# A change to a kernel

A Trainium2 kernel in Tile. Each change is traced through the code before it is run; then its result is given, and at the end why.

## The inputs

From the reference program:

~~~python
D_MODEL = 1024
BATCH = 1
SEQ = 256
DEPTH = 2
HEAD_DIM = 64
ROT_DIM = HEAD_DIM // 4
ROPE_THETA = 500000.0
EPS = 1e-6
Q_BLOCK = 128
A_HEADS = 4
IDX_HEADS = 8
IDX_DIM = 64
INDEX_TOPK = 256
B_HEADS = 4
MOBA_BLOCK = 256
MOBA_TOPK = 3
MOBA_Q_CHUNK = 16
C_HEADS = 4
C_VDIM = 2 * HEAD_DIM
D_FF = 2816
WIDTH_A = A_HEADS * HEAD_DIM
WIDTH_B = B_HEADS * HEAD_DIM
WIDTH_C = C_HEADS * C_VDIM
MIX_WIDTH = WIDTH_A + WIDTH_B + WIDTH_C
IN_SPLITS = (A_HEADS * HEAD_DIM, HEAD_DIM, HEAD_DIM, IDX_HEADS * IDX_DIM, IDX_DIM, IDX_HEADS,
             B_HEADS * HEAD_DIM, B_HEADS * HEAD_DIM, B_HEADS * HEAD_DIM,
             C_HEADS * 2 * HEAD_DIM, C_HEADS * 2 * HEAD_DIM, C_HEADS * C_VDIM,
             D_MODEL, D_MODEL, D_MODEL)
IN_WIDTH = sum(IN_SPLITS)
GDN_HEADS = 8
GDN_DK = 128
GDN_DV = 128
GDN_CONV = 4
CHUNK = 64
CNV_CH = 1024
CNV_K = 31
W_Q = GDN_HEADS * GDN_DK
W_K = GDN_HEADS * GDN_DK
W_V = GDN_HEADS * GDN_DV
W_Z = GDN_HEADS * GDN_DV
W_BETA = GDN_HEADS
def setup_inputs(seed=0):
    out = dict(first_inputs(seed))
    for name, value in second_inputs(seed + 1).items():
        if name != "x":
            out[name + "_2"] = value
    return out
def setup_inputs(seed=0):
    import zlib
    import numpy as np
    out = dict(_drawn_inputs(seed))
    spreads = {}
    factors = {'ffn1_norm_pre_2': 3.247,
     'ffn1_norm_post_2': 4.784,
     'mix_norm_post_2': 3.25,
     'gdn_norm_w_2': 11.846,
     'cnv_pw1_b_2': 4.087,
     'cnv_ln_g_2': 9.733,
     'cnv_ln_b_2': 4.214,
     'ffn2_norm_pre_2': 4.865,
     'ffn2_norm_post_2': 20.233,
     'cnv_b_o_2': 7.399}
    for name, (base, spread) in spreads.items():
        noise = np.random.default_rng([zlib.crc32(name.encode()), seed]).standard_normal(out[name].shape)
        drawn = base * np.exp(spread * noise) if base else spread * noise
        out[name] = __import__('jax').numpy.asarray(drawn.astype(out[name].dtype))
    for name, factor in factors.items():
        out[name] = (out[name] * factor).astype(out[name].dtype)
    return out
~~~

## The kernel

This version passes the check below. Parts that the changes do not touch are left out, as marked.

~~~python
import math
from contextlib import ExitStack
import numpy as np
import concourse.bass as bass
import concourse.tile as tile
from concourse import mybir
F32 = mybir.dt.float32
F32R = mybir.dt.float32r
I32 = mybir.dt.int32
AF = mybir.ActivationFunctionType
OP = mybir.AluOpType
PSUM = bass.MemoryType.PSUM
T = 256
# ... lines 14 to 16 left out
MF = 22
HOLD = 2
FIRST = 3
IN_SPLITS = (256, 64, 64, 512, 64, 8, 256, 256, 256, 512, 512, 512, 1024, 1024, 1024)
M1_UNITS = (384, 384, 200, 384, 384, 384, 384, 384, 384)
# ... lines 22 to 27 stand in the diff
    SLOTS = 9
    PIECE = 512
# ... lines 30 to 36 left out
    def _place(self, sizes):
        used, at = list(self.used), []
# ... lines 39 to 70 left out
            st = k.wst.tile([128, 2 * self.PIECE], F32, name="wst")
# ... lines 72 to 79 left out
        self.queue.append([(s, m) for s, m in zip(at, sizes)])
    def get(self):
        if not self.queue:
            self.pump(force=True)
        u = self.queue.pop(0)
        self.pump()
        return u
# ... lines 87 to 95 left out
class K:
    def __init__(self, tc, ctx, a):
        self.tc, self.nc, self.a = tc, tc.nc, a
        nc = self.nc
        self.per = ctx.enter_context(tc.tile_pool(name="per", bufs=1))
        self.wst = ctx.enter_context(tc.tile_pool(name="wst", bufs=3))
        self.sm = ctx.enter_context(tc.tile_pool(name="sm", bufs=4))
        self.wk = ctx.enter_context(tc.tile_pool(name="wk", bufs=1))
        self.pa = ctx.enter_context(tc.tile_pool(name="pa", bufs=4, space=PSUM))
        self.pg = ctx.enter_context(tc.tile_pool(name="pg", bufs=3, space=PSUM))
# ... lines 106 to 113 left out
        self.ident = self.cst[:, 0:128]
        self.vec = self.per.tile([128, a["vec"].shape[1]], F32, name="vec")
        nc.gpsimd.dma_start(out=self.vec, in_=a["vec"])
        self.ones = self.per.tile([128, 128], F32, name="ones")
        nc.vector.memset(self.ones, 1.0)
# ... lines 119 to 124 stand in the diff
    def k15(self, shape=(128, 384), dt=F32):
        return self.ph.tile(list(shape), dt, name="k15", bufs=7)
    def k2(self, shape=(128, 512), dt=F32):
        return self.wk.tile(list(shape), dt, name="k2", bufs=5)
# ... lines 129 to 134 stand in the diff
        nc, sm = self.nc, self.sm
        hv = sm.tile([128, n], F32, name="rs_h")
# ... lines 137 to 141 left out
        for _ in range(3):
            nc.vector.tensor_mul(a, out, out)
            nc.vector.tensor_mul(a, a, hv)
# ... lines 145 to 153 stand in the diff
        ps = self.pm.tile([128, 512], F32, name="pm")
# ... lines 155 to 161 stand in the diff
    class SumSq:
        def __init__(self, k):
            self.k, self.n = k, 0
            self.acc = k.k2()
        def add(self, pair):
# ... lines 167 to 172 left out
            sq = k.k2()
            nc.scalar.activation(sq, pair, AF.Square)
            self.last = sq
            if self.n < 4:
                nc.gpsimd.tensor_add(self.acc, self.acc, sq)
        def sums(self):
            k = self.k
            nc = k.nc
            ps = k.pm.tile([128, 512], F32, name="pm")
# ... lines 182 to 189 stand in the diff
        for i in range(2):
            c = 2 * j + i
            nc.scalar.activation(self.xh[j][:, i, :], self.x[j][:, i, :], AF.Copy, scale=g[:, c:c + 1])
            nc.vector.scalar_tensor_tensor(self.xl[j][:, i, :], self.x[j][:, i, :], g[:, c:c + 1],
                                           self.xh[j][:, i, :].bitcast(F32), op0=OP.mult, op1=OP.subtract)
# ... lines 195 to 213 left out
        self.rb = self.bcast_row(self.rc)
# ... lines 215 to 219 left out
        held = []
# ... lines 221 to 224 left out
            gu[m] = (wv, self.pg.tile([128, 2, T], F32, name="pg"), w)
# ... lines 226 to 312 left out
    def _post_norm(self, acc, fss, g, scale, next_g, rc=None):
        nc, sm = self.nc, self.sm
# ... lines 315 to 328 left out
        rb = self.bcast_row(rr)
# ... lines 330 to 340 left out
        nc, sm, per, a = self.nc, self.sm, self.per, self.a
# ... lines 342 to 386 left out
    def rope(self, v, kind):
        nc = self.nc
        H = v.shape[2]
# ... lines 390 to 397 left out
    def head_rstd(self, v):
        nc = self.nc
        H = v.shape[2]
        sq = self.ph.tile([128, 2, 6, 64], F32, name="tok", bufs=3)[:, :, :H, :]
        nc.gpsimd.tensor_mul(sq, v, v)
        ms = self.sm.tile([128, 2 * H], F32, name="hd_m")
        nc.vector.tensor_reduce(ms.rearrange("p (a h) -> p a h", a=2), sq, axis=mybir.AxisListType.X, op=OP.add)
# ... lines 405 to 408 left out
    def to_dims(self, src, scale=None):
# ... lines 410 to 416 stand in the diff
        else:
            nc.scalar.activation(out, ps[:, :T], AF.Copy, scale=scale)
        return out
# ... lines 420 to 427 stand in the diff
        P = self.k15()
# ... lines 429 to 437 left out
        for t in range(2):
            nc.scalar.activation(P[:, part[t]], P[:, part[t]], AF.Exp, bias=nb[:, t:t + 1], scale=sc[:, t:t + 1],
                                 accum_out=su[:, t:t + 1])
        nc.vector.reciprocal(rs, su)
        return P, rs, part
    def p_t(self, P):
# ... lines 444 to 450 stand in the diff
    def split(self, hi, lo, src, scale=None):
        nc = self.nc
        if scale is None:
            nc.scalar.activation(hi, src, AF.Copy)
            nc.vector.tensor_sub(lo, src, hi.bitcast(F32))
        else:
            nc.scalar.activation(hi, src, AF.Copy, scale=scale)
            nc.vector.scalar_tensor_tensor(lo, src, scale, hi.bitcast(F32), op0=OP.mult, op1=OP.subtract)
    def proj_tok(self, ns, first=False):
        W = self.W
        parts, views, ps = [], [], []
        for n in ns:
# ... lines 463 to 465 left out
            ps.append([self.pg.tile([128, 512], F32, name="pg") if len(ps) == 0 else
                       self.pa.tile([128, 512], F32, name="acc") for t in range(2)])
        def one(u, t, kk):
# ... lines 469 to 471 left out
            self.mm3r(ps[u][t][:, :ns[u]], (x[0][:, s], x[1][:, s]), (w[0][:, kk, :], w[1][:, kk, :]),
                      first=kk == 0, last=kk == 7)
# ... lines 474 to 478 left out
        for p in parts:
            W.free(p)
# ... lines 481 to 489 stand in the diff
    def _mixer1(self, l, next_g):
        nc, sm, W = self.nc, self.sm, self.W
# ... lines 492 to 495 left out
        def tok_of(ps, n):
            tk = self.ph.tile([128, 2, 6, 64], F32, name="tok", bufs=3)
            for t in range(2):
                nc.scalar.activation(tk[:, t].rearrange("p h d -> p (h d)")[:, :n], ps[t][:, :n], AF.Copy,
                                     scale=self.rc[:, t:t + 1])
# ... lines 501 to 551 left out
        bias = self.k15()
        for t in range(2):
            for _ in range(8):
# ... lines 555 to 557 left out
        nc.vector.tensor_scalar(bias, idx, -1.5e30, -1.0e30, op0=OP.is_gt, op1=OP.mult)
# ... lines 559 to 566 stand in the diff
            for t in range(2):
                nc.vector.tensor_scalar(P[:, part[t]], P[:, part[t]], rs[:, t:t + 1], None, op0=OP.mult)
            return self.p_t(P)
        def new_split():
            return (self.k1(dt=F32R), self.k1(dt=F32R))
        oa = []
        for h in range(4):
# ... lines 574 to 576 left out
            PT = normed(*self.softmax(ps, bias, sa[h // 2][:, :, h % 2]))
# ... lines 578 to 586 left out
        kb = [self.to_dims(pair(tk, 4), gq[:, 3:4])]
# ... lines 588 to 593 left out
        vb = []
# ... lines 595 to 606 left out
        pr = self.ph.tile([128, 2, 64], F32, name="lam_p", bufs=1)
# ... lines 608 to 639 left out
        vc = [[], []]
# ... lines 641 to 649 left out
        co = []
        css = sm.tile([128, 8], F32, name="css", bufs=2)
        for h in range(4):
            P = [self.softmax(self.scores(qc[h], kc[h], 64 * c), mask, sc[2 * h + c]) for c in range(2)]
            part = P[0][2]
            w1 = sm.tile([128, 2], F32, name="w1")
            nc.vector.tensor_scalar(w1, P[1][1], lam[:, 2:3], None, op0=OP.mult)
            p0, p1 = P[0][0], P[1][0]
            for t in range(2):
                nc.vector.tensor_scalar(p0[:, part[t]], p0[:, part[t]], P[0][1][:, t:t + 1], None, op0=OP.mult)
                nc.vector.scalar_tensor_tensor(p0[:, part[t]], p1[:, part[t]], w1[:, t:t + 1], p0[:, part[t]],
# ... lines 661 to 669 stand in the diff
            for t in range(2):
                nc.scalar.activation(sq[:, t, :], o[:, t, :], AF.Square, accum_out=css[:, 2 * h + t:2 * h + t + 1])
            co.append(o)
# ... lines 673 to 676 left out
        for h in range(4):
# ... lines 678 to 684 stand in the diff
            return [self.gate_pair(self.ph.tile([128, 2, T], F32, name="gt", bufs=8)) for _ in range(4)]
        def branch(o, kn, nd):
            for j in range(4):
                if j % (nd // 256) == 0:
                    p, = W.get()
                    w = [t.rearrange("p (k n) -> p k n", k=kn) for t in W.view(p)]
                ps = self.pg.tile([128, 2, T], F32, name="pg")
                for i in range(2):
                    c = (256 * j + 128 * i) % nd
                    for kk in range(kn):
                        self.mm3(ps[:, i, :], [t[:, kk, c:c + 128] for t in w], o[kk],
                                 first=kk == 0 and i == 0, last=kk == kn - 1)
# ... lines 697 to 699 left out
        ga, gb = gates(), gates()
        for j, ps in branch(oa, 2, 1024):
            nc.vector.scalar_tensor_tensor(ga[j], ga[j], 1.0, ps, op0=OP.add, op1=OP.mult)
        for j, ps in branch(ob, 2, 1024):
# ... lines 704 to 707 left out
        for j, ps in branch(oc, 4, 512):
            nc.vector.scalar_tensor_tensor(gc[j], gc[j], 1.0, ps, op0=OP.add, op1=OP.mult)
            nc.vector.tensor_add(ga[j], ga[j], gc[j])
            for i in range(2):
                m = (self.k1(dt=F32R), self.k1(dt=F32R))
                self.split(*m, ga[j][:, i, :])
                mh.append(m)
        self.start_norm()
# ... lines 716 to 721 stand in the diff
        ps = self.pg.tile([128, 2, T], F32, name="pg")
        for i in range(2):
# ... lines 724 to 733 stand in the diff
            us = []
            for j in js:
                p, = W.get()
                us.append((j, p, [t.rearrange("p (g k n) -> p g k n", g=2, k=8) for t in W.view(p)],
                           pool.tile([128, 2, T], F32, name="acc" if pool is self.pa else "pg")))
            for kp in range(4):
                for j, p, w, ps in us:
                    for i in range(2):
                        for kk in (2 * kp, 2 * kp + 1):
                            self.mm3(ps[:, i, :], [t[:, i, kk, :] for t in w], x(kk),
                                     first=kk == 0 and i == 0, last=kk == 7)
# ... lines 745 to 747 left out
    def m2_scalars(self, l):
        nc, sm, W, m2 = self.nc, self.sm, self.W, self.m2
        p, = W.get()
        w = [t.rearrange("p (k n) -> p k n", k=8) for t in W.view(p)]
        ps = self.pm.tile([128, 512], F32, name="pm")
        for kk in range(8):
            self.mm3(ps[0:16, 0:T], [t[:, kk, :] for t in w], self.xk(kk), first=kk == 0, last=kk == 7)
        W.free(p)
        lg = self.k1()
# ... lines 757 to 763 stand in the diff
        for t in range(2):
            r = self.rc[:, t:t + 1]
            nc.vector.tensor_scalar(be[:, t], p2[:, 16 * t:16 * t + 8], r, None, op0=OP.mult)
            nc.vector.tensor_scalar(a[:, t], p2[:, 16 * t + 8:16 * t + 16], r, None, op0=OP.mult)
        nc.scalar.activation(be, be, AF.Tanh, scale=0.5)
        nc.vector.tensor_scalar(be, be, 1.0, 0.5, op0=OP.add, op1=OP.mult)
# ... lines 770 to 784 left out
        p3 = self.pa.tile([128, 512], F32, name="acc")
# ... lines 786 to 795 stand in the diff
        nc.vector.tensor_mul(bE, be, eG)
        gb = sm.tile([128, 2, 2, 8], F32, name="gb", bufs=1)
        nc.vector.tensor_copy(gb[:, :, 0, :], G)
# ... lines 799 to 810 stand in the diff
        ps = [self.pg.tile([128, 2, T], F32, name="pg") for _ in range(2)]
        dst = [ps[0][:, 0, :], ps[0][:, 1, :], ps[1][:, 0, :]]
        for kp in range(4):
            for i in range(3):
# ... lines 815 to 822 stand in the diff
            nc.vector.tensor_mul(ci[:, 3:], dst[i], self.rb)
            y = self.k1()
            tap = lambda j: self.v(f"cw{l}{j}")[:, 8 * i + h:8 * i + h + 1]
            nc.scalar.activation(y, ci[:, 3:3 + T], AF.Copy, scale=tap(3))
            for j in range(3):
                nc.vector.scalar_tensor_tensor(y, ci[:, j:j + T], tap(j), y, op0=OP.mult, op1=OP.add)
            th = self.k1()
# ... lines 830 to 837 stand in the diff
        def pre():
            return self.pm.tile([128, 512], F32, name="pm")
        def two(ps):
            return ps[:, :T].rearrange("p (a b) -> p a b", a=2)
# ... lines 842 to 848 stand in the diff
        nc.scalar.activation(kn, two(pk), AF.Copy)
        scr = m2.tile([128, 128], F32, name="scr", bufs=1)
        for t in range(2):
            nc.scalar.activation(scr, kn[:, t], AF.Square, accum_out=ss[:, t:t + 1])
        nc.vector.tensor_scalar(ss, ss, 4.0e-6, None, op0=OP.add)
# ... lines 854 to 863 stand in the diff
        qd = m2.tile([128, T], F32, name="qd", bufs=3)
        cd = sm.tile([128, 4], F32, name="cd", bufs=6)
        for t in range(2):
            nc.vector.scalar_tensor_tensor(dT[:, t], pr[:, sl[t]], c["nG"][:, t, h:h + 1], up, op0=OP.add, op1=OP.add)
        nc.scalar.activation(qd, pr[:, 0:T], AF.Exp)
        nc.scalar.activation(dT, dT, AF.Exp)
# ... lines 870 to 904 stand in the diff
        dB, _, kb, _, vb, _, _, _ = parts
        sl = (slice(0, 128), slice(128, 256))
# ... lines 907 to 910 left out
        X, Y = m2.tile(BT, F32, name="X", bufs=2), m2.tile(BT, F32, name="Y", bufs=1)
        idb = self.ident[:, None, :].to_broadcast(BT)
        for lev in range(6):
            Bo = m2.tile(BT, F32, name="Bo", bufs=2)
            nc.gpsimd.tensor_mul(Bo, dB, self.lev[:, lev:lev + 1, :].to_broadcast(BT))
# ... lines 916 to 924 stand in the diff
                yield
# ... lines 926 to 938 stand in the diff
            yield
# ... lines 940 to 950 stand in the diff
    def scan(self, l, h, st, parts, u, wT):
        nc, m2 = self.nc, self.m2
        _, dT, _, kd, _, qd, cd, vT = parts
        def acc():
            return self.pa.tile([128, 512], F32, name="acc")
        S = [None]
        o = vT.rearrange("p (a b) -> p a b", a=2)
        po = None
        for i in range(4):
# ... lines 960 to 990 stand in the diff
        ps = self.pg.tile([128, 2, T], F32, name="pg")
        for i in range(2):
# ... lines 993 to 1007 stand in the diff
        tap = lambda i: self.v(f"dw{l}")[:, 31 * j + i:31 * j + i + 1]
        nc.scalar.activation(y, hp[:, 0:T], AF.Identity, scale=tap(0), bias=self.v(f"dwb{l}")[:, j:j + 1])
        for i in range(1, POOL_TAPS):
            t = self.m2h.tile([128, T], F32, name="cp", bufs=2)
            nc.scalar.activation(t, hp[:, i:i + T], AF.Copy, scale=tap(i))
            nc.gpsimd.tensor_add(y, y, t)
        for i in range(POOL_TAPS, 31):
            nc.vector.scalar_tensor_tensor(y, hp[:, i:i + T], tap(i), y, op0=OP.mult, op1=OP.add)
        return y
    def layernorm_silu(self, l, ys, out):
        nc, sm = self.nc, self.sm
        s = self.k1()
        nc.gpsimd.tensor_add(s, ys[0], ys[1])
# ... lines 1021 to 1027 stand in the diff
            if i == 0:
                nc.scalar.activation(q, y, AF.Square)
            else:
                t = self.k1()
                nc.scalar.activation(t, y, AF.Square)
# ... lines 1033 to 1039 stand in the diff
        self.rsqrt(r, v, 2)
# ... lines 1041 to 1055 stand in the diff
        self.m2h = ctx.enter_context(self.tc.tile_pool(name=f"m2h{l}", bufs=1))
        inner = ExitStack()
        self.m2 = inner.enter_context(self.tc.tile_pool(name=f"m2a{l}", bufs=1))
        st = dict(o=[], sq=sm.tile([128, 8, 2], F32, name="st_q", bufs=1), so=sm.tile([128, 8, 2], F32, name="st_o", bufs=1))
        self.hpwb = sm.tile([128, 16], F32, name="hpwb", bufs=1)
# ... lines 1061 to 1103 stand in the diff
        self.rsqrt(fo, sqf, 16)
        nc.vector.tensor_scalar(fo, fo, 128.0 ** -0.5, None, op0=OP.mult)
        nc.vector.scalar_tensor_tensor(sof, sof, 1.0 / 128.0, fo, op0=OP.mult, op1=OP.mult)
        nc.vector.tensor_mul(sof, sof, fo)
# ... lines 1108 to 1115 stand in the diff
            w = [t.rearrange("p (g k n) -> p g k n", g=2, k=8) for t in W.view(p)]
            ps = self.pg.tile([128, 2, T], F32, name="pg")
            for i in range(2):
                for kk in range(8):
# ... lines 1120 to 1150 stand in the diff
            for i in range(2):
                y = self.k1()
                nc.scalar.activation(y, ps[:, i, :], AF.Identity, bias=bo[:, 2 * j + i:2 * j + i + 1])
                nc.vector.scalar_tensor_tensor(gb[j][:, i, :], gb[j][:, i, :], 1.0, y, op0=OP.add, op1=OP.mult)
            nc.vector.tensor_add(ga[j], ga[j], gb[j])
# ... lines 1156 to 1163 left out
        for j, ps in self.square_out(lambda kk: ms[kk], self.pa):
# ... lines 1165 to 1174 left out
    return out + dn[MF - FIRST:]
# ... lines 1176 to 1188 stand in the diff
        out.append((p[:, at:at + 8 * n], (8 * n,)))
        at += 8 * n
    g = pair_units(g)
    one = pair_units
# ... lines 1193 to 1240 left out
        kn = w.shape[0] // 128
# ... lines 1242 to 1246 left out
    qa, ka, va, qi, ki, wi, qb, kb, vb, qc, kc, vc, ga, gb, gc = [(o[i], o[i + 1]) for i in range(15)]
# ... lines 1248 to 1257 left out
    same = q[:, None] // 64 == q[None, :] // 64
# ... lines 1259 to 1316 left out
def kernel(**inputs):
# ... lines 1318 to 1321 left out
    args = dict(meta)
# ... lines 1323 to 1325 left out
        args[name] = nc.dram_tensor(f"in_{name}_dram", x.shape, mybir.dt.from_np(x.dtype), kind="ExternalInput").ap()
    args["xo"] = nc.dram_tensor("out_0_dram", (128, 8, T), F32, kind="ExternalOutput").ap()
# ... lines 1328 to 1332 left out
~~~

## The check

Each version is built for the chip and then run in the instruction-level simulator with its race detector on. The run must end, and the outputs must be finite and agree with the reference within bounds. A version can fail by a data race, a semaphore race, a deadlock, NaN or inf, wrong values, a read of memory that it has not written, or a refusal by the build. The simulator fills memory that was never written with NaN and refuses most reads of bytes that still belong to an earlier tile. Tile gives a tile its slot at its first write; tiles of one tag take their slots in the order in which the code first writes them, while other ready work may be reordered; a deadlock over slots is found when the kernel is built.

## Change 1, to the kernel above

~~~diff
--- before.py
+++ after.py
@@ -22,6 +22,8 @@
 AHEAD = 4
 URGENT = 1000
 POOL_TAPS = 20
+PIN = True
+GATES = {-2: (0, 1), 5: (2,), 6: (3,)}
 INV_FREQ = (1.0, 0.1939227432012558, 0.03760603070259094, 0.007292664609849453, 0.0014142135623842478,
             0.00027424818836152554, 5.3182957344688475e-05, 1.0313385246263351e-05)
 class Weights:
@@ -119,6 +121,7 @@
         self.lev = self.per.tile([128, 6, 128], mybir.dt.bfloat16, name="lev")
         nc.gpsimd.dma_start(out=self.lev, in_=a["lev"])
         self.W = None
+        self.pin = False
         self.rope_tables()
     def k1(self, shape=(128, T), dt=F32):
         return self.wk.tile(list(shape), dt, name="k1", bufs=28)
@@ -129,6 +132,13 @@
     def v(self, name):
         o, n = self.a["_vec"][name]
         return self.vec[:, o:o + n]
+    def mm(self, *args, **kw):
+        self._in_order(self.nc.tensor.matmul(*args, **kw))
+    def tp(self, *args):
+        self._in_order(self.nc.tensor.transpose(*args))
+    def _in_order(self, ins):
+        if self.pin:
+            self.tc.keep_in_program_order(ins)
     def urgent(self):
         return self.tc.high_priority(offset=URGENT)
     def rsqrt(self, out, v, n):
@@ -145,9 +155,9 @@
             nc.vector.scalar_tensor_tensor(out, a, 1.5, out, op0=OP.add, op1=OP.mult)
     def mm3(self, out, w, x, first, last, **kw):
         nc = self.nc
-        nc.tensor.matmul(out, w[0], x[0], start=first, stop=False, skip_group_check=True)
-        nc.tensor.matmul(out, w[0], x[1], start=False, stop=False, skip_group_check=True)
-        nc.tensor.matmul(out, w[1], x[0], start=False, stop=last, skip_group_check=True)
+        self.mm(out, w[0], x[0], start=first, stop=False, skip_group_check=True)
+        self.mm(out, w[0], x[1], start=False, stop=False, skip_group_check=True)
+        self.mm(out, w[1], x[0], start=False, stop=last, skip_group_check=True)
     def bcast_row(self, col2):
         nc = self.nc
         dg = self.k1((128, 2, 128))
@@ -155,7 +165,7 @@
         for t in range(2):
             nc.vector.tensor_scalar(dg[:, t, :], self.ident, col2[:, t:t + 1], None, op0=OP.mult)
         for t in range(2):
-            nc.tensor.matmul(ps[:, t * 128:(t + 1) * 128], self.ones, dg[:, t, :], start=True, stop=True)
+            self.mm(ps[:, t * 128:(t + 1) * 128], self.ones, dg[:, t, :], start=True, stop=True)
         rb = self.k1()
         nc.scalar.activation(rb, ps[:, :T], AF.Copy)
         return rb
@@ -182,8 +192,8 @@
             for t in range(2):
                 parts = [(s, h) for s in (self.acc, self.last) for h in range(2)]
                 for i, (s, h) in enumerate(parts):
-                    nc.tensor.matmul(ps[:, t:t + 1], s[:, h * T + t * 128:h * T + t * 128 + 128],
-                                     k.ones[:, 0:1], start=i == 0, stop=i == 3)
+                    k.mm(ps[:, t:t + 1], s[:, h * T + t * 128:h * T + t * 128 + 128],
+                         k.ones[:, 0:1], start=i == 0, stop=i == 3)
             return ps[:, 0:2]
     def split_x(self, j, g):
         nc = self.nc
@@ -410,7 +420,7 @@
         nc = self.nc
         ps = self.pa.tile([128, 512], F32, name="acc")
         for t in range(2):
-            nc.tensor.transpose(ps[:, t * 128:(t + 1) * 128], src(t), self.ident)
+            self.tp(ps[:, t * 128:(t + 1) * 128], src(t), self.ident)
         out = self.k1()
         if scale is None:
             nc.scalar.activation(out, ps[:, :T], AF.Copy)
@@ -420,8 +430,8 @@
     def scores(self, q, k, p0):
         ps = self.pa.tile([128, 512], F32, name="acc")
         r = slice(p0, p0 + 64)
-        self.nc.tensor.matmul(ps[:, 0:128], q[r, 0:128], k[r, 0:128], start=True, stop=True)
-        self.nc.tensor.matmul(ps[:, 128:384], q[r, 128:256], k[r, :], start=True, stop=True)
+        self.mm(ps[:, 0:128], q[r, 0:128], k[r, 0:128], start=True, stop=True)
+        self.mm(ps[:, 128:384], q[r, 128:256], k[r, :], start=True, stop=True)
         return ps
     def softmax(self, ps, mask, sc):
         nc, sm = self.nc, self.sm
@@ -444,7 +454,7 @@
         nc = self.nc
         ps = self.pa.tile([128, 512], F32, name="acc")
         for i in range(3):
-            nc.tensor.transpose(ps[:, i * 128:(i + 1) * 128], P[:, i * 128:(i + 1) * 128], self.ident)
+            self.tp(ps[:, i * 128:(i + 1) * 128], P[:, i * 128:(i + 1) * 128], self.ident)
         out = self.k15()
         nc.scalar.activation(out, ps[:, :384], AF.Copy)
         return out
@@ -481,9 +491,9 @@
         return ps
     def mm3r(self, out, x, w, first, last):
         nc = self.nc
-        nc.tensor.matmul(out, x[0], w[0], start=first, stop=False, skip_group_check=True)
-        nc.tensor.matmul(out, x[1], w[0], start=False, stop=False, skip_group_check=True)
-        nc.tensor.matmul(out, x[0], w[1], start=False, stop=last, skip_group_check=True)
+        self.mm(out, x[0], w[0], start=first, stop=False, skip_group_check=True)
+        self.mm(out, x[1], w[0], start=False, stop=False, skip_group_check=True)
+        self.mm(out, x[0], w[1], start=False, stop=last, skip_group_check=True)
     def mixer1(self, l, next_g):
         with self.tc.tile_pool(name=f"m1{l}", bufs=1) as self.ph:
             self._mixer1(l, next_g)
@@ -559,8 +569,8 @@
         nc.vector.tensor_add(bias, bias, mask)
         def pv_t(PT, v, out, half):
             ps = self.pa.tile([128, 512], F32, name="acc")
-            nc.tensor.matmul(ps[:, 0:256], v(0), PT[:, 0:256], start=True, stop=False, skip_group_check=True)
-            nc.tensor.matmul(ps[:, 128:256], v(1), PT[:, 256:384], start=False, stop=True, skip_group_check=True)
+            self.mm(ps[:, 0:256], v(0), PT[:, 0:256], start=True, stop=False, skip_group_check=True)
+            self.mm(ps[:, 128:256], v(1), PT[:, 256:384], start=False, stop=True, skip_group_check=True)
             r = slice(64 * half, 64 * half + 64)
             self.split(out[0][r], out[1][r], ps[r, 0:256])
         def normed(P, rs, part):
@@ -661,9 +671,9 @@
                                                op0=OP.mult, op1=OP.add)
             PT = self.p_t(p0)
             ps = self.pa.tile([128, 512], F32, name="acc")
-            nc.tensor.matmul(ps[:, 0:128], PT[:, 0:128], vc[0][h], start=True, stop=True)
-            nc.tensor.matmul(ps[:, 128:256], PT[:, 128:256], vc[0][h], start=True, stop=False)
-            nc.tensor.matmul(ps[:, 128:256], PT[:, 256:384], vc[1][h], start=False, stop=True)
+            self.mm(ps[:, 0:128], PT[:, 0:128], vc[0][h], start=True, stop=True)
+            self.mm(ps[:, 128:256], PT[:, 128:256], vc[0][h], start=True, stop=False)
+            self.mm(ps[:, 128:256], PT[:, 256:384], vc[1][h], start=False, stop=True)
             o = self.k1((128, 2, 128))
             nc.scalar.activation(o, ps[:, :256].rearrange("p (a b) -> p a b", a=2), AF.Copy)
             sq = self.k1((128, 2, 128))
@@ -678,7 +688,7 @@
             ps = self.pa.tile([128, 512], F32, name="acc")
             for t in range(2):
                 nc.vector.tensor_scalar(co[h][:, t, :], co[h][:, t, :], cr[:, 2 * h + t:2 * h + t + 1], None, op0=OP.mult)
-                nc.tensor.transpose(ps[:, t * 128:(t + 1) * 128], co[h][:, t, :], self.ident)
+                self.tp(ps[:, t * 128:(t + 1) * 128], co[h][:, t, :], self.ident)
             oc.append(new_split())
             self.split(*oc[-1], ps[:, :T], gs)
         def gates():
@@ -716,6 +726,10 @@
         for j, ps in self.square_out(lambda kk: mh[kk], self.pa):
             self.update(j, ps, next_g)
     def gate_pair(self, g):
+        for _ in self.gate_steps(g):
+            pass
+        return g
+    def gate_steps(self, g):
         nc, W = self.nc, self.W
         p, = W.get()
         w = [t.rearrange("p (g k n) -> p g k n", g=2, k=8) for t in W.view(p)]
@@ -724,10 +738,10 @@
             for kk in range(8):
                 self.mm3(ps[:, i, :], [t[:, i, kk, :] for t in w], self.xk(kk), first=kk == 0 and i == 0,
                          last=kk == 7)
+                yield
         W.free(p)
         nc.vector.tensor_mul(g, ps, self.rb[:, None, :].to_broadcast([128, 2, T]))
         nc.scalar.activation(g, g, AF.Tanh, scale=0.5)
-        return g
     def square_out(self, x, pool):
         W = self.W
         for js in ((0, 1), (2,), (3,)):
@@ -757,7 +771,7 @@
         nc.vector.tensor_copy(lg[0:16], ps[0:16, 0:T])
         p2 = self.pa.tile([128, 512], F32, name="acc")
         for t in range(2):
-            nc.tensor.transpose(p2[:, 16 * t:16 * t + 16], lg[0:16, t * 128:t * 128 + 128], self.ident[0:16, 0:16])
+            self.tp(p2[:, 16 * t:16 * t + 16], lg[0:16, t * 128:t * 128 + 128], self.ident[0:16, 0:16])
         c = m2.tile([128, 12, 2, 8], F32, name="sc", bufs=1)
         be, a, x, e, s, s2, q, G, nG, eG, bE, kd = [c[:, i] for i in range(12)]
         row = lambda n: self.row[:, self.a["_row"][n] + 8 * l:][:, :8][:, None, :].to_broadcast([128, 2, 8])
@@ -786,10 +800,10 @@
         cum = self.cst[:, self.a["_cst"]["cum"]:][:, :128]
         last = self.cst[:, self.a["_cst"]["last"]:][:, :128]
         qf, Gf = q.rearrange("p a b -> p (a b)"), G.rearrange("p a b -> p (a b)")
-        nc.tensor.matmul(p3[:, 0:16], cum, qf, start=True, stop=True)
+        self.mm(p3[:, 0:16], cum, qf, start=True, stop=True)
         nc.vector.tensor_copy(Gf, p3[:, 0:16])
         nc.vector.tensor_scalar(nG, G, -1.0, None, op0=OP.mult)
-        nc.tensor.matmul(p3[:, 16:32], last, Gf, start=True, stop=True)
+        self.mm(p3[:, 16:32], last, Gf, start=True, stop=True)
         nc.vector.tensor_sub(kd.rearrange("p a b -> p (a b)"), p3[:, 16:32], Gf)
         nc.scalar.activation(kd, kd, AF.Exp)
         nc.scalar.activation(eG, G, AF.Exp)
@@ -799,12 +813,12 @@
         nc.vector.tensor_copy(gb[:, :, 1, :], be)
         p4 = self.pa.tile([128, 512], F32, name="acc")
         for t in range(2):
-            nc.tensor.transpose(p4[0:16, t * 128:t * 128 + 128], gb[:, t].rearrange("p a b -> p (a b)"), self.ident)
+            self.tp(p4[0:16, t * 128:t * 128 + 128], gb[:, t].rearrange("p a b -> p (a b)"), self.ident)
         rows = m2.tile([16, T], F32, name="rows", bufs=1)
         nc.vector.tensor_copy(rows, p4[0:16, 0:T])
         nc.vector.tensor_scalar(s, be, 0.5, None, op0=OP.mult)
         return dict(nG=nG, bE=bE, kd=kd, hb=s, rows=rows)
-    def qkv(self, l, h):
+    def qkv(self, l, h, raw):
         nc, m2 = self.nc, self.m2
         p, = self.W.get()
         w = [t.rearrange("p (g k n) -> p g k n", g=3, k=8) for t in self.W.view(p)]
@@ -815,8 +829,8 @@
                 for kk in (2 * kp, 2 * kp + 1):
                     self.mm3(dst[i], [t[:, i, kk, :] for t in w], self.xk(kk), first=kk == 0 and i != 1,
                              last=kk == 7)
+                    yield
         self.W.free(p)
-        raw = []
         for i in range(3):
             ci = m2.tile([128, 3 + T], F32, name="ci", bufs=2)
             nc.gpsimd.memset(ci[:, 0:3], 0.0)
@@ -830,8 +844,7 @@
             nc.scalar.activation(th, y, AF.Tanh, scale=0.5)
             nc.vector.scalar_tensor_tensor(y, th, 1.0, y, op0=OP.add, op1=OP.mult)
             raw.append(y)
-        return raw
-    def head_in(self, l, h, c, st, raw):
+    def head_in(self, l, h, c, st, raw, parts):
         nc, sm, m2 = self.nc, self.sm, self.m2
         BT = [128, 2, 128]
         qT, kT, vT = raw
@@ -842,7 +855,7 @@
         sl = (slice(0, 128), slice(128, 256))
         pk = pre()
         for t in range(2):
-            nc.tensor.transpose(pk[:, sl[t]], kT[:, sl[t]], self.ident)
+            self.tp(pk[:, sl[t]], kT[:, sl[t]], self.ident)
         ss = sm.tile([128, 2], F32, name="k_s")
         rk = sm.tile([128, 2], F32, name="k_r")
         kn = m2.tile(BT, F32, name="kn", bufs=1)
@@ -854,10 +867,11 @@
         self.rsqrt(rk, ss, 2)
         for t in range(2):
             nc.scalar.activation(kn[:, t], kn[:, t], AF.Copy, scale=rk[:, t:t + 1])
+        yield
         pr = pre()
         for i in range(2):
             r = 8 * i + h
-            nc.tensor.matmul(pr[:, T * i:T * i + T], self.ident[0:16, r:r + 1].to_broadcast([16, 128]), c["rows"],
+            self.mm(pr[:, T * i:T * i + T], self.ident[0:16, r:r + 1].to_broadcast([16, 128]), c["rows"],
                              start=True, stop=True)
         up = self.cst[:, self.a["_cst"]["up"]:][:, :128]
         dT, dB = m2.tile(BT, F32, name="dT", bufs=3), m2.tile(BT, F32, name="dB", bufs=2)
@@ -870,35 +884,41 @@
         nc.vector.tensor_mul(dB, dT, pr[:, T:2 * T].rearrange("p (a b) -> p a b", a=2))
         nc.vector.tensor_copy(cd, qd[:, 63:T:64])
         nc.gpsimd.tensor_mul(qd, qd, qT)
+        yield
         pt = pre()
         for t in range(2):
-            nc.tensor.transpose(pt[:, sl[t]], kn[:, t], self.ident)
+            self.tp(pt[:, sl[t]], kn[:, t], self.ident)
         kTn = m2.tile([128, T], F32, name="kTn", bufs=1)
         nc.scalar.activation(kTn, pt[:, :T], AF.Copy)
+        yield
         p1 = pre()
         for t in range(2):
-            nc.tensor.matmul(p1[:, sl[t]], kTn[:, sl[t]], kTn[:, sl[t]], start=True, stop=True)
+            self.mm(p1[:, sl[t]], kTn[:, sl[t]], kTn[:, sl[t]], start=True, stop=True)
         nc.vector.tensor_mul(dB, dB, two(p1))
+        yield
         kb, kd = m2.tile(BT, F32, name="kb", bufs=2), m2.tile(BT, F32, name="kd", bufs=3)
         nc.gpsimd.tensor_mul(kb, kn, c["bE"][:, :, h:h + 1].to_broadcast(BT))
         nc.gpsimd.tensor_mul(kd, kn, c["kd"][:, :, h:h + 1].to_broadcast(BT))
         pv = pre()
         vb = m2.tile(BT, F32, name="vb", bufs=2)
         for t in range(2):
-            nc.tensor.transpose(pv[:, sl[t]], vT[:, sl[t]], self.ident)
+            self.tp(pv[:, sl[t]], vT[:, sl[t]], self.ident)
         for t in range(2):
             nc.scalar.activation(vb[:, t], pv[:, sl[t]], AF.Copy, scale=c["hb"][:, t, h:h + 1])
+        yield
         p1 = pre()
         for t in range(2):
-            nc.tensor.matmul(p1[:, sl[t]], kTn[:, sl[t]], qT[:, sl[t]], start=True, stop=True)
+            self.mm(p1[:, sl[t]], kTn[:, sl[t]], qT[:, sl[t]], start=True, stop=True)
         nc.vector.tensor_mul(dT, dT, two(p1))
+        yield
         sq = self.k1()
         nc.scalar.activation(sq, qT, AF.Square)
         pq = pre()
         for t in range(2):
-            nc.tensor.matmul(pq[:, t:t + 1], sq[:, sl[t]], self.ones[:, 0:1], start=True, stop=True)
+            self.mm(pq[:, t:t + 1], sq[:, sl[t]], self.ones[:, 0:1], start=True, stop=True)
         nc.vector.tensor_copy(st["sq"][:, h, :], pq[:, 0:2])
-        return dB, dT, kb, kd, vb, qd, cd, vT
+        parts += [dB, dT, kb, kd, vb, qd, cd, vT]
+        yield
     def solve(self, parts, out):
         nc, m2 = self.nc, self.m2
         BT = [128, 2, 128]
@@ -916,9 +936,9 @@
             pq = acc()
             for t in range(2):
                 if lev:
-                    nc.tensor.matmul(pq[:, sl[t]], Bo[:, t], Y[:, t], start=True, stop=True)
+                    self.mm(pq[:, sl[t]], Bo[:, t], Y[:, t], start=True, stop=True)
                 else:
-                    nc.tensor.transpose(pq[:, sl[t]], Bo[:, t], self.ident)
+                    self.tp(pq[:, sl[t]], Bo[:, t], self.ident)
             if lev == 0:
                 nc.vector.tensor_sub(X, idb, Bo)
                 nc.vector.scalar_tensor_tensor(Y, two(pq), -1.0, idb, op0=OP.mult, op1=OP.add)
@@ -926,13 +946,14 @@
                 continue
             Q = m2.tile(BT, F32, name="Q", bufs=2)
             nc.scalar.activation(Q, two(pq), AF.Copy)
+            yield
             if lev < 5:
                 py = acc()
                 for t in range(2):
-                    nc.tensor.matmul(py[:, sl[t]], X[:, t], Q[:, t], start=True, stop=True)
+                    self.mm(py[:, sl[t]], X[:, t], Q[:, t], start=True, stop=True)
             px = acc()
             for t in range(2):
-                nc.tensor.matmul(px[:, sl[t]], Q[:, t], X[:, t], start=True, stop=True)
+                self.mm(px[:, sl[t]], Q[:, t], X[:, t], start=True, stop=True)
             if lev < 5:
                 nc.vector.tensor_sub(Y, Y, two(py))
             nc.vector.tensor_sub(X, X, two(px))
@@ -940,11 +961,11 @@
         u, wT = m2.tile(BT, F32, name="u", bufs=2), m2.tile(BT, F32, name="wT", bufs=2)
         pu = acc()
         for t in range(2):
-            nc.tensor.matmul(pu[:, sl[t]], X[:, t], vb[:, t], start=True, stop=True)
+            self.mm(pu[:, sl[t]], X[:, t], vb[:, t], start=True, stop=True)
         nc.scalar.activation(u, two(pu), AF.Copy)
         pw = acc()
         for t in range(2):
-            nc.tensor.matmul(pw[:, sl[t]], kb[:, t], X[:, t], start=True, stop=True)
+            self.mm(pw[:, sl[t]], kb[:, t], X[:, t], start=True, stop=True)
         nc.scalar.activation(wT, two(pw), AF.Copy)
         out += [u, wT]
         yield
@@ -960,31 +981,33 @@
             t, r = i // 2, slice(64 * (i % 2), 64 * (i % 2) + 64)
             if i:
                 p1 = acc()
-                nc.tensor.matmul(p1[:, :128], wT[:, t], S[i], start=True, stop=True)
+                self.mm(p1[:, :128], wT[:, t], S[i], start=True, stop=True)
                 nc.vector.tensor_sub(u[r, t], u[r, t], p1[r, :128])
+                yield
             if i < 3:
                 p2 = acc()
-                nc.tensor.matmul(p2[:, :128], kd[r, t], u[r, t], start=True, stop=True)
+                self.mm(p2[:, :128], kd[r, t], u[r, t], start=True, stop=True)
                 s = m2.tile([128, 128], F32, name="S", bufs=4)
                 if i:
                     nc.vector.scalar_tensor_tensor(s, S[i], cd[:, i:i + 1], p2[:, :128], op0=OP.mult, op1=OP.add)
                 else:
                     nc.vector.tensor_copy(s, p2[:, :128])
                 S.append(s)
+                yield
             if i % 2:
                 po = acc()
-                nc.tensor.matmul(po[:, :128], dT[:, t], u[:, t], start=True, stop=False, skip_group_check=True)
+                self.mm(po[:, :128], dT[:, t], u[:, t], start=True, stop=False, skip_group_check=True)
                 for j in (i - 1, i):
                     if j:
                         rj = slice(64 * (j % 2), 64 * (j % 2) + 64)
-                        nc.tensor.matmul(po[rj, :128], qd[:, 64 * j:64 * j + 64], S[j], start=False, stop=True,
+                        self.mm(po[rj, :128], qd[:, 64 * j:64 * j + 64], S[j], start=False, stop=True,
                                          skip_group_check=True)
                 nc.scalar.activation(o[:, t], po[:, :128], AF.Copy)
                 scr = m2.tile([128, 128], F32, name="scr2", bufs=1)
                 nc.scalar.activation(scr, o[:, t], AF.Square, accum_out=st["so"][:, h, t:t + 1])
-            yield
+                yield
         st["o"].append(o)
-    def glu(self, l, j):
+    def glu(self, l, j, ys):
         nc = self.nc
         p, = self.W.get()
         w = [t.rearrange("p (g k n) -> p g k n", g=2, k=8) for t in self.W.view(p)]
@@ -993,15 +1016,17 @@
             for kk in range(8):
                 self.mm3(ps[:, i, :], [t[:, i, kk, :] for t in w], self.xk(kk), first=kk == 0 and i == 0,
                          last=kk == 7)
+                yield
         self.W.free(p)
         hp = self.m2h.tile([128, 30 + T], F32, name="hp", bufs=4)
         nc.gpsimd.memset(hp[:, 0:30], 0.0)
-        t = self.k2((128, 2, T))
-        nc.vector.tensor_mul(t, ps, self.rb[:, None, :].to_broadcast([128, 2, T]))
-        nc.scalar.activation(t[:, 1, :], t[:, 1, :], AF.Tanh, scale=0.5, bias=self.hpwb[:, 8 + j:9 + j])
-        nc.scalar.activation(t[:, 0, :], t[:, 0, :], AF.Identity, scale=0.5, bias=self.hpwb[:, j:j + 1])
-        nc.vector.scalar_tensor_tensor(hp[:, 30:], t[:, 1, :], 1.0, t[:, 0, :], op0=OP.add, op1=OP.mult)
-        return hp
+        t = [self.k1() for _ in range(2)]
+        for i in range(2):
+            nc.vector.tensor_mul(t[i], ps[:, i, :], self.rb)
+        nc.scalar.activation(t[1], t[1], AF.Tanh, scale=0.5, bias=self.hpwb[:, 8 + j:9 + j])
+        nc.scalar.activation(t[0], t[0], AF.Identity, scale=0.5, bias=self.hpwb[:, j:j + 1])
+        nc.vector.scalar_tensor_tensor(hp[:, 30:], t[1], 1.0, t[0], op0=OP.add, op1=OP.mult)
+        ys.append(self.dwconv(l, j, hp))
     def dwconv(self, l, j, hp):
         nc = self.nc
         y = self.k1()
@@ -1021,7 +1046,7 @@
         for y in ys[2:]:
             nc.gpsimd.tensor_add(s, s, y)
         ps = self.pm.tile([128, 512], F32, name="pm")
-        nc.tensor.matmul(ps[:, :T], self.ones, s, start=True, stop=True)
+        self.mm(ps[:, :T], self.ones, s, start=True, stop=True)
         q = self.k1()
         for i, y in enumerate(ys):
             nc.vector.scalar_tensor_tensor(y, ps[:, :T], -1.0 / 1024.0, y, op0=OP.mult, op1=OP.add)
@@ -1033,7 +1058,7 @@
                 nc.gpsimd.tensor_add(q, q, t)
         ps = self.pm.tile([128, 512], F32, name="pm")
         for t in range(2):
-            nc.tensor.matmul(ps[:, t:t + 1], q[:, t * 128:t * 128 + 128], self.ones[:, 0:1], start=True, stop=True)
+            self.mm(ps[:, t:t + 1], q[:, t * 128:t * 128 + 128], self.ones[:, 0:1], start=True, stop=True)
         v = sm.tile([128, 2], F32, name="ms")
         r = sm.tile([128, 2], F32, name="ln_r")
         nc.vector.tensor_scalar(v, ps[:, 0:2], 1.0 / 1024.0, 1e-5, op0=OP.mult, op1=OP.add)
@@ -1041,15 +1066,22 @@
         rb = self.bcast_row(r)
         for i, y in enumerate(ys):
             nc.vector.tensor_mul(y, y, rb)
-            nc.scalar.activation(y, y, AF.Identity, scale=self.v(f"lng{l}")[:, i:i + 1],
-                                 bias=self.v(f"lnb{l}")[:, i:i + 1])
-            t = self.k1()
-            nc.scalar.activation(t, y, AF.Tanh, scale=0.5)
-            nc.vector.scalar_tensor_tensor(y, t, 1.0, y, op0=OP.add, op1=OP.mult)
+            nc.scalar.activation(y, y, AF.Silu, scale=self.v(f"lng{l}")[:, i:i + 1], bias=self.v(f"lnb{l}")[:, i:i + 1])
             o = (out(), out())
-            nc.scalar.activation(o[0], y, AF.Copy, scale=0.5)
-            nc.vector.scalar_tensor_tensor(o[1], y, 0.5, o[0].bitcast(F32), op0=OP.mult, op1=OP.subtract)
+            self.split(*o, y)
             yield o
+    def weave(self, streams):
+        streams = [[0.5 / n, n, s, u] for s, n, u in streams]
+        while streams:
+            at = min(streams, key=lambda x: x[0])
+            if at[3]:
+                with self.urgent():
+                    more = next(at[2], self)
+            else:
+                more = next(at[2], self)
+            if more is self:
+                streams.remove(at)
+            at[0] += 1.0 / at[1]
     def mixer2(self, l, next_g):
         nc, sm, W = self.nc, self.sm, self.W
         ctx = ExitStack()
@@ -1061,43 +1093,32 @@
         nc.vector.tensor_scalar(self.hpwb, self.v(f"pwb{l}"), 0.5, None, op0=OP.mult)
         c = self.m2_scalars(l)
         ys = []
-        raw, parts, sol = {}, {}, {}
-        def glu(h):
-            hp = self.glu(l, h)
-            ys.append(self.dwconv(l, h, hp))
-        def prepare(h):
-            if h < 8:
-                parts[h] = self.head_in(l, h, c, st, raw.pop(h))
-        def project(h):
-            if h < 8:
-                raw[h] = self.qkv(l, h)
-        def recur(h):
-            steps = []
-            if h < 7:
-                sol[h + 1] = []
-                steps.append(self.solve(parts[h + 1], sol[h + 1]))
-            if h >= 0:
-                steps.append(self.scan(l, h, st, parts[h], *sol[h]))
-            with self.urgent():
-                while steps:
-                    for s in list(steps):
-                        if next(s, steps) is steps:
-                            steps.remove(s)
-        project(0)
-        project(1)
-        prepare(0)
-        recur(-1)
-        prepare(1)
-        project(2)
-        for h in range(8):
-            recur(h)
-            prepare(h + 2)
-            project(h + 3)
-            glu(h)
+        raw, parts, sol = [[[] for _ in range(8)] for _ in range(3)]
+        ga = [self.k2((128, 2, T)) for _ in range(4)]
+        def stage(h, scan=True, solve=True, prepare=True, project=True, glu=True, gates=()):
+            some = []
+            if scan:
+                some.append((self.scan(l, h, st, parts[h], *sol[h]), 9, True))
+            if solve:
+                some.append((self.solve(parts[h + 1], sol[h + 1]), 12, True))
+            if prepare:
+                some.append((self.head_in(l, h + 2, c, st, raw[h + 2], parts[h + 2]), 7, True))
+            if project:
+                some.append((self.qkv(l, h + 3, raw[h + 3]), 24, False))
+            if glu:
+                some.append((self.glu(l, h + 1, ys), 16, False))
+            for j in gates:
+                some.append((self.gate_steps(ga[j]), 16, False))
+            self.weave(some)
+        for _ in self.qkv(l, 0, raw[0]):
+            pass
+        self.pin = PIN
+        for h in range(-2, 8):
+            stage(h, h >= 0, -1 <= h < 7, h < 6, h < 5, -1 <= h < 7, GATES.get(h, ()))
+        self.pin = False
         inner.close()
         self.m2 = ctx.enter_context(self.tc.tile_pool(name=f"m2b{l}", bufs=1))
         sp = lambda: self.m2.tile([128, T], F32R, name="sp", bufs=16)
-        gate = lambda: self.gate_pair(self.m2.tile([128, 2, T], F32, name="gt", bufs=4))
         fo, f2 = [sm.tile([128, 16], F32, name=n, bufs=1) for n in ("fo", "f2")]
         sqf, sof = [st[n].rearrange("p a b -> p (a b)") for n in ("sq", "so")]
         nc.vector.tensor_scalar(sqf, sqf, 4.0e-6, None, op0=OP.add)
@@ -1108,8 +1129,6 @@
         nc.vector.tensor_scalar(sof, sof, 1e-6, None, op0=OP.add)
         self.rsqrt(f2, sof, 16)
         nc.vector.tensor_mul(fo, fo, f2)
-        nw = sm.tile([128, 1], F32, name="nw", bufs=1)
-        nc.vector.tensor_scalar(nw, self.v(f"nw{l}"), 0.5, None, op0=OP.mult)
         oT = []
         for j in range(4):
             p, = W.get()
@@ -1120,31 +1139,28 @@
                     self.mm3(ps[:, i, :], [t[:, i, kk, :] for t in w], self.xk(kk), first=kk == 0 and i == 0,
                              last=kk == 7)
             W.free(p)
-            z = self.k2((128, 2, T))
-            th = self.k2((128, 2, T))
-            nc.vector.tensor_mul(z, ps, self.rb[:, None, :].to_broadcast([128, 2, T]))
-            nc.scalar.activation(th, z, AF.Tanh, scale=0.5)
-            nc.vector.scalar_tensor_tensor(z, th, 1.0, z, op0=OP.add, op1=OP.mult)
             for i in range(2):
                 h = 2 * j + i
+                z = self.k1()
+                nc.vector.tensor_mul(z, ps[:, i, :], self.rb)
+                nc.scalar.activation(z, z, AF.Silu)
                 po = self.pa.tile([128, 512], F32, name="acc")
                 for t in range(2):
-                    nc.vector.tensor_scalar(st["o"][h][:, t], st["o"][h][:, t], fo[:, 2 * h + t:2 * h + t + 1], None,
-                                            op0=OP.mult)
-                    nc.tensor.transpose(po[:, t * 128:t * 128 + 128], st["o"][h][:, t], self.ident)
-                nc.vector.scalar_tensor_tensor(z[:, i, :], po[:, :T], nw, z[:, i, :], op0=OP.mult, op1=OP.mult)
+                    nc.scalar.activation(st["o"][h][:, t], st["o"][h][:, t], AF.Copy,
+                                         scale=fo[:, 2 * h + t:2 * h + t + 1])
+                    self.tp(po[:, t * 128:t * 128 + 128], st["o"][h][:, t], self.ident)
+                nc.vector.scalar_tensor_tensor(z, po[:, :T], self.v(f"nw{l}"), z, op0=OP.mult, op1=OP.mult)
                 o = (sp(), sp())
-                self.split(*o, z[:, i, :])
+                self.split(*o, z)
                 oT.append(o)
         cn = lambda: self.m2.tile([128, T], F32R, name="sp", bufs=16)
-        ga = [gate() for _ in range(4)]
         for j, ps in self.square_out(lambda kk: oT[kk], self.pg):
             nc.vector.scalar_tensor_tensor(ga[j], ga[j], 1.0, ps, op0=OP.add, op1=OP.mult)
         cs = list(self.layernorm_silu(l, ys, cn))
         gb = []
         yb = None
         for j in range(4):
-            gb.append(self.gate_pair(self.k2((128, 2, T))))
+            gb.append(self.gate_pair(self.m2.tile([128, 2, T], F32, name="gt", bufs=4)))
         bo = self.v(f"bo{l}")
         ms = []
         for j, ps in self.square_out(lambda kk: cs[kk], self.pg):
@@ -1176,13 +1192,12 @@
 def pair_units(ap):
     return [(ap[i], (2048,)) for i in range(ap.shape[0])]
 def mixer2_units(s, h, z, g, o, c, w):
-    out = [(s, (128,))]
     qkv, glu = [(h[i][:, :3072], (3072,)) for i in range(8)], [(h[i][:, 3072:], (2048,)) for i in range(8)]
-    out += qkv[:3]
-    for i in range(8):
-        out += qkv[i + 3:i + 4] + glu[i:i + 1]
-    g = pair_units(g)
-    return out + pair_units(z) + g[:4] + pair_units(o) + g[4:] + pair_units(c) + pair_units(w)
+    z, g, o, c, w = [pair_units(x) for x in (z, g, o, c, w)]
+    out = [(s, (128,)), qkv[0]]
+    for i in range(-2, 7):
+        out += qkv[i + 3:i + 4] + (glu[i + 1:i + 2] if i > -2 else []) + [g[j] for j in GATES.get(i, ())]
+    return out + z + o + g[4:] + c + w
 def mixer1_units(p, g, a, b, c, o):
     out, at = [], 0
     for n in M1_UNITS:
~~~

### Trace

1. Hunks in order.
- Constants `PIN = True` and `GATES = {-2: (0, 1), 5: (2,), 6: (3,)}`. `self.pin` starts False.
- New `mm`, `tp` and `_in_order` call `tc.keep_in_program_order(ins)` on each TensorE instruction while `pin` is set.
- `mm3`, `mm3r`, `bcast_row`, `sums`, `to_dims`, `scores`, `p_t`, `pv_t`, the mixer 1 products, `m2_scalars` and the layernorm sums go through these wrappers with the same operands.
- `gate_pair` becomes a wrapper over the generator `gate_steps`, which yields after each `mm3`; it uses tag "pg".
- `qkv`, `head_in`, `solve`, `scan` and `glu` become generators or gain yields. Results go into the lists `raw`, `parts`, `sol`, `ys`.
- `glu` takes two `k1` tiles in place of one `k2`.
- Layernorm and z use `AF.Silu` in place of tanh; the 0.5 factors and `nw` go.
- `weave` interleaves the streams, and `mixer2` runs `stage(h)` for h = -2..7 with pin on. `ga` moves to four `k2` tiles, `gb` to tag "gt".
- `mixer2_units` reorders the weight units.

2. Wrappers. `mm` passes every argument and keyword through, so starts, stops and operands are unchanged. `tp` passes three positionals, as before. Outside the stages `pin` is False and the wrapper adds nothing, because `_in_order` tests `if self.pin`.

3. Does the weight order match the order of `W.get()`? The new list begins s, qkv0; then for i=-2: qkv1, g0, g1; i=-1: qkv2, glu0; i=4: qkv7, glu5; i=5: glu6, g2 (`qkv[8:9]` is empty); i=6: glu7, g3; then z, o, g[4:], c, w. In `weave`, first keys are 0.5/24 = 0.0208 for `qkv` and 0.03125 for `glu` and gates. `min` takes the earlier entry on a tie, so the calls come as qkv, glu, gates. The tail reads z, then `square_out(oT)`, then four `gb` gates, then c and w. The lists agree. Slot placement inside `Weights` is left out.

4. Are the lists filled before they are unpacked? `self.scan(..., *sol[h])` is evaluated when stage h starts. `solve(parts[h], sol[h])` ran to its end in stage h-1, since `weave` loops `while streams`, so `sol[h]` holds `[u, wT]`. `head_in(h+2)` unpacks `raw[h+2]`, filled by `qkv(h+2)` in stage h-1; for h=-2 by the plain loop over `qkv(l, 0, raw[0])`. `parts[h+1]` was completed by `head_in` in stage h-1. Every trip from -2 to 7 finds its input.

5. `k1`, 28 slots. At stage 4: five outputs held in vT tiles, six ys, one vT of head 5, three raw of head 6, three of head 7, `rb`, and temporaries th, sq, two t: 23. At stage 7: eight outputs, eight ys and `rb`, 17. It fits.

6. `k2`, 5 slots. `ga` takes four through the mixer. The former users inside it, `t` of `glu` and `z` of the z loop, now use `k1`, `th` of the z loop is gone, and `gb` uses "gt" with four slots. `SumSq` needs `acc` and `sq`; where it starts in mixer 2 is left out. The `ga` tiles are last needed around the printed `tensor_add(ga[j], ga[j], gb[j])` and left-out lines just after it. No fault follows from what is printed.

7. "acc" banks, 4 slots, under pinning. In `solve`, `pq` is read by the `Q` copy before any later matmul is needed, and `py`, `px` by vector subtractions that depend only on issued matmuls. In `scan`, each of `p1`, `p2`, `po` is completed and read between yields. Each old accumulator is released by work whose TensorE inputs come earlier in program order, so waiting for a slot cannot circle back. The single-use `pre()` tiles of `head_in` also have their matmuls and readers within one step.

8. "pg" banks: `tile_pool(name="pg", bufs=3, space=PSUM)`. These groups, unlike those of step 7, stay open across many yields. `qkv` opens two tiles, `ps = [... for _ in range(2)]`; `glu` opens one; `gate_steps` one. Stages -1..4: 2 + 1 = 3. Stage 5: glu and gate, 2. Stage 6: 2. Stage -2: `project` is true, `glu` is false (`-1 <= h` fails), and `GATES[-2]` gives two gates: 2 + 1 + 1 = 4 against 3 slots. Can the fourth tile wait safely?

9. Stage -2 by hand. Streams: head_in (n=7), qkv(1) (24), gate 0 (16), gate 1 (16).
- Key 0.0208: qkv step 1 writes `dst[0]`, the first "pg" slot.
- Key 0.03125: gate 0 step 1 writes its tile, the second slot; gate 1 step 1, the third slot.
- 0.0625: qkv step 2. 0.0714: head_in. 0.09375: gates' step 2. 0.104 and 0.146: qkv steps 3 and 4, which are i=1 on `dst[1]`, still in the first tile. 0.156: gates' step 3.
- 0.1875: qkv step 5 is i=2, kp=0, and first writes `dst[2]` = `ps[1][:, 0, :]`. This is the fourth tile.
The slots came from qkv(0) before, whose tiles are released after its three `tensor_mul(ci[:, 3:], dst[i], self.rb)`; those do not depend on this stage.

10. What can release one of the three? The first tile is read by `tensor_mul(ci[:, 3:], dst[i], self.rb)` only after kk=7 of i=0 and i=1, which are qkv steps 20 and 22. Each gate tile is read by `nc.vector.tensor_mul(g, ps, ...)` after its 16th step, and each has had three. So every release needs TensorE instructions later in the program than qkv step 5.

11. Could the scheduler run gate 0's remaining 13 steps first? Without pinning they would be ready work that may be reordered. But `self.pin = PIN` is set before the first stage, and `mm3` reaches `self.tc.keep_in_program_order(ins)` for each of its matmuls. By that call's name, gate 0's step 4 must follow qkv step 5. Its body is not printed; that it holds kept instructions to their order is the only reading its name and use give. Step 5 waits for a slot; the slot waits for matmuls behind step 5. This is a cycle in the build's slot assignment.

12. Remaining places. Silu replaces y·(tanh(y/2)+1)/2: layernorm drops the 0.5 in the split and z drops the 0.5 in `nw`, so values match. Scaling `st["o"]` by an ACTIVATE with a `[128,1]` scale is a form the Trainium skill's ScalarE page allows. In `qkv`, `dst[0]` and `dst[1]` share a bank and `first=kk == 0 and i != 1` sets the start only once there; the Trainium skill's PSUM page says a second group may begin on cleared bits.

13. Weighing. Data flow, weight order, `k1` and values hold. The four "pg" tiles opened by stage -2 over three slots, with TensorE order fixed, form a cycle met on every schedule, before any run. The residual doubt is the exact force of `keep_in_program_order`. The forecast is a deadlock found when the kernel is built.

Verdict before the run: it deadlocks (chance of passing: 10 in 100).

### Result

The version deadlocked.

~~~text
DeadlockException: Deadlock detected!
Tile hpwb_28304 (needed by I-28305, InstTensorScalarPtr from kernel.py::1093) is waiting for a slot of tag 'hpwb' (without tag= or offset=, a tile's tag is its name) of pool 'sm' (bufs=1); all of that tag's slots are held by hpwb_17891.
Tile hp_20612 (needed by I-20613, InstMemset from kernel.py::1022) is waiting for a slot of tag 'hp' (without tag= or offset=, a tile's tag is its name) of pool 'm2h0' (bufs=4); all of that tag's slots are held by hp_18766, hp_19226, hp_19668, hp_20146.
Tile wst_18391 (needed by I-18392, InstDMACopy from kernel.py::74) is waiting for a slot of tag 'wst' (without tag= or offset=, a tile's tag is its name) of pool 'wst' (bufs=3); all of that tag's slots are held by wst_18340, wst_18346, wst_18385.
Tile ci_18374 (needed by I-18375, InstMemset from kernel.py::836) is waiting for a slot of tag 'ci' (without tag= or offset=, a tile's tag is its name) of pool 'm2a0' (bufs=2); all of that tag's slots are held by ci_18352, ci_18363.
Tile pg_18092 (needed by I-18153, InstMatmult from kernel.py::136) is waiting for a slot of tag 'pg' (without tag= or offset=, a tile's tag is its name) of pool 'pg' (bufs=3); all of that tag's slots are held by pg_18091, pg_18096, pg_18100.
If the tiles on a line above must be live at the same time, raise bufs= for their tag or give some of them another tag.
  line 1343, in kernel: with tile.TileContext(nc) as tc:
~~~

## Trying a fix

Steps 8 to 11 found this: `pg_18092` is `ps[1]` of `qkv`, refused because `pg_18091`, `pg_18096` and `pg_18100` fill `bufs=3`. Every stage must open at most three "pg" tiles; only -2 opens four. Moving gate 1 to stage 5 keeps pinning and weaving.

~~~diff
--- before.py
+++ after.py
@@ -24,5 +24,5 @@
 POOL_TAPS = 20
 PIN = True
-GATES = {-2: (0, 1), 5: (2,), 6: (3,)}
+GATES = {-2: (0,), 5: (1, 2), 6: (3,)}
 INV_FREQ = (1.0, 0.1939227432012558, 0.03760603070259094, 0.007292664609849453, 0.0014142135623842478,
             0.00027424818836152554, 5.3182957344688475e-05, 1.0313385246263351e-05)
~~~

Stage -2 now opens 2 + 1 tiles, and stage 5, which has no `qkv`, opens one for `glu` and two for gates, also three. `mixer2_units` reads the same `GATES`, so weights keep the order of `W.get()`. `ga` still needs four `k2` slots. The risks are the left-out placement in `Weights`, which now holds three units together in stage 5, and a second fault hidden by the early deadlock; both look smaller than the fault removed. Chance of passing: 77 in 100.

The patched version passed the check.

The run confirms that, with at most three "pg" tiles open in any stage, the build ends and the values hold; the patched version was not run on a chip. The patch cures the fault and gives up only gate 1's overlap with stage -2. "Every stage must open at most three" is too strict: the limit is on tiles open at once. By the count of "pg" tiles alone, stage 6, with one gate and `glu`, could have taken gate 1 instead; that was not run.

## Why change 1 failed

The rule is the pool's `bufs=3` together with the pinned order: a first write may wait for a slot only if the matmuls that free the slot stand earlier in TensorE order. It comes from the printed pool line and from `keep_in_program_order`, whose body is not printed; the runs support that reading. Before the change `qkv`, `glu` and `gate_pair` each stood whole in the code before the next began, and no order was pinned.

On a chip. The build stops while the instructions are being ordered, so no program exists and nothing reaches a chip.

The trace in hindsight. The forecast was right, by the real cause. Steps 8 to 11 decided it, and their counts hold. One slip in step 9: "The slots came from qkv(0)" covers three slots, but `qkv` creates two tiles, so the third came from an earlier user; the finding stands. Step 11 rested on a call whose body is not printed; the results support its reading. Steps 3 and 6 leaned on left-out parts of `Weights` and `SumSq`; the message leaves them open, and the pass of the patched version shows no fault there.

To carry over. When accumulation groups are interleaved under a pinned TensorE order, count for each stage the PSUM tiles open at once against the tag's `bufs`. Then check that each release needs only matmuls earlier in that order.
